# A change to a kernel

A Trainium2 kernel in Tile for eight cores. Each change is traced through the code before it is run; then its result is given, and at the end why.

## The inputs

From the reference program:

~~~python
D_MODEL = 1024
BATCH = 1
SEQ = 256
DEPTH = 1
DEC_BATCH = 1
DEC_SEQ = 1024
PAST_LEN = 128
N_META = 16
ATTN_WIDTH = D_MODEL // 2
POOL_WIDTH = D_MODEL // 2
MIX_WIDTH = ATTN_WIDTH + POOL_WIDTH
N_ATTN_HEADS = 4
ATTN_DV = ATTN_WIDTH // N_ATTN_HEADS
ATTN_DQK = ATTN_DV // 2
QK_COLS = N_ATTN_HEADS * 2 * ATTN_DQK
POOL_WINDOWS = (2, 4, 8, 16)
N_POOL_GROUPS = len(POOL_WINDOWS)
POOL_GROUP = POOL_WIDTH // N_POOL_GROUPS
IN_COLS = 2 * QK_COLS + ATTN_WIDTH + POOL_WIDTH
D_FF = 2816
N_BUCKETS = 32
MAX_DISTANCE = 128
Q_BLOCK = 128
EPS = 1e-6
kernel_name = "hymba_diffattn_pool_macaron_encoder"
_drawn_inputs = setup_float32
def setup_float32(seed: int = 0) -> dict:
    key = jax.random.key(0)
    ks = jax.random.split(key, 32)
    f32 = jnp.float32
    def nrm(k, shape, scale):
        return jax.random.normal(k, shape, f32) * scale
    def gain(k, shape):
        return 1.0 + 0.02 * jax.random.normal(k, shape, f32)
    return {
        "x_prompt": nrm(ks[0], (BATCH, SEQ, D_MODEL), 1.0),
        "x_sample": nrm(ks[1], (DEC_BATCH, DEC_SEQ, D_MODEL), 1.0),
        "meta_tokens": nrm(ks[2], (N_META, D_MODEL), 1.0),
        "rel_bias_table": nrm(ks[3], (N_BUCKETS, N_ATTN_HEADS), 0.5),
        "norm_ffn1": gain(ks[4], (DEPTH, D_MODEL)),
        "ffn1_w_gate": nrm(ks[5], (DEPTH, D_MODEL, D_FF), D_MODEL ** -0.5),
        "ffn1_w_up": nrm(ks[6], (DEPTH, D_MODEL, D_FF), D_MODEL ** -0.5),
        "ffn1_w_down": nrm(ks[7], (DEPTH, D_FF, D_MODEL), D_FF ** -0.5),
        "norm_mix": gain(ks[8], (DEPTH, D_MODEL)),
        "w_in": nrm(ks[9], (DEPTH, D_MODEL, IN_COLS), D_MODEL ** -0.5),
        "lambda_q1": nrm(ks[10], (DEPTH, ATTN_DQK), 0.1),
        "lambda_k1": nrm(ks[11], (DEPTH, ATTN_DQK), 0.1),
        "lambda_q2": nrm(ks[12], (DEPTH, ATTN_DQK), 0.1),
        "lambda_k2": nrm(ks[13], (DEPTH, ATTN_DQK), 0.1),
        "subln_gain": gain(ks[14], (DEPTH, ATTN_DV)),
        "pool_w": nrm(ks[15], (DEPTH, N_POOL_GROUPS, POOL_GROUP, POOL_GROUP), POOL_GROUP ** -0.5),
        "pool_scale": 1.0 + 0.1 * jax.random.normal(ks[16], (DEPTH, POOL_WIDTH), f32),
        "w_out": nrm(ks[17], (DEPTH, MIX_WIDTH, D_MODEL), MIX_WIDTH ** -0.5),
        "norm_ffn2": gain(ks[18], (DEPTH, D_MODEL)),
        "ffn2_w_gate": nrm(ks[19], (DEPTH, D_MODEL, D_FF), D_MODEL ** -0.5),
        "ffn2_w_up": nrm(ks[20], (DEPTH, D_MODEL, D_FF), D_MODEL ** -0.5),
        "ffn2_w_down": nrm(ks[21], (DEPTH, D_FF, D_MODEL), D_FF ** -0.5),
        "norm_final": gain(ks[22], (D_MODEL,)),
    }
def setup_float32(seed=0):
    import zlib
    import numpy as np
    out = dict(_drawn_inputs(seed))
    spreads = {}
    factors = {'norm_ffn1': 5.617,
     'norm_mix': 2.991,
     'lambda_q1': 200.0,
     'subln_gain': 119.135,
     'norm_ffn2': 25.93,
     'norm_final': 22.502,
     'lambda_q2': 64.0,
     'lambda_k2': 33.496,
     'pool_scale': 7.147}
    for name, (base, spread) in spreads.items():
        noise = np.random.default_rng([zlib.crc32(name.encode()), seed]).standard_normal(out[name].shape)
        drawn = base * np.exp(spread * noise) if base else spread * noise
        out[name] = __import__('jax').numpy.asarray(drawn.astype(out[name].dtype))
    for name, factor in factors.items():
        out[name] = (out[name] * factor).astype(out[name].dtype)
    return out
def setup_inputs():
    return {k: jnp.asarray(v).astype(jnp.bfloat16) for k, v in setup_float32(0).items()}
~~~

## The kernel

This version passes the check below.

~~~python
import math
import numpy as np
import concourse.bass as bass
import concourse.tile as tile
from concourse import mybir
from concourse.replica_groups import get_hbm_peer
BF = mybir.dt.bfloat16
FH = mybir.dt.float16
F32 = mybir.dt.float32
AF = mybir.ActivationFunctionType
ALU = mybir.AluOpType
PSUM = bass.MemoryType.PSUM
CORES8 = ("core_a", "core_b", "hbm")
GROUPS = [list(range(8))]
EPS = 1e-6
LNEXP = "natural_log_exp_and_others"
SILU = "silu_and_others"
NR = 162
NQ = 160
NLINE = 2304
MSCALE = 2.0 ** -6
def input_shard_spec():
    return {
        "x_sample": (None, ("core_a", "core_b"), None),
        "x_prompt": (None, ("core_a", "core_b"), None),
        "meta_tokens": (("core_a", "core_b"), None),
        "ffn1_w_gate": (None, None, "hbm"),
        "ffn1_w_up": (None, None, "hbm"),
        "ffn1_w_down": (None, "hbm", None),
    }
def _bucket(rel):
    ret = np.where(rel > 0, 16, 0)
    n = np.abs(rel)
    nf = np.maximum(n, 1).astype(np.float32)
    large = 8 + (np.log(nf / np.float32(8)) / np.float32(math.log(16.0)) * np.float32(8)).astype(np.int32)
    large = np.minimum(large, 15)
    return ret + np.where(n < 8, n, large)
def _onehot():
    rel = np.arange(NLINE) - 1039
    b = _bucket(rel)
    return (b[None, :] == np.arange(32)[:, None]).astype(np.float32)
def _counts():
    out = np.zeros((8, 4, NQ), np.float32)
    for r in range(8):
        for g, w in enumerate((2, 4, 8, 16)):
            for base, n, length, lo in ((16 + 128 * r, 128, 1040, 0), (16 + 32 * r, 32, 272, 128)):
                pos = base + np.arange(n)
                c = np.clip(pos + w // 2, 0, length) - np.clip(pos - w // 2, 0, length)
                out[r, g, lo:lo + n] = 1.0 / c
    return out.reshape(8, 4 * NQ)
def kernel(tc, ins, outs):
    nc = tc.nc
    act, dve, pe, pool, sp = nc.scalar, nc.vector, nc.tensor, nc.gpsimd, nc.sync
    DOWN = 0.5 / MSCALE
    with tc.tile_pool(name="const", bufs=1) as cp, tc.tile_pool(name="gu", bufs=8) as gup, tc.tile_pool(
        name="dn", bufs=4
    ) as dnp, tc.tile_pool(name="work", bufs=1) as wk, tc.tile_pool(name="rot", bufs=2) as rot, tc.tile_pool(
        name="psO", bufs=2, space=PSUM
    ) as pO, tc.tile_pool(name="psS", bufs=2, space=PSUM) as pS, tc.tile_pool(name="psA", bufs=2, space=PSUM) as pA:
        def bank(pool_):
            return pool_.tile([128, 512], F32, name="bk", tag="t")
        def quads(pool_):
            return pool_.tile([128, 4, 128], F32, name="bk4", tag="t")
        def two():
            return pS.tile([128, 2, 512], F32, name="bk2", tag="t")
        ms_cm = tc.manual_schedule(engines={mybir.EngineType.PE, mybir.EngineType.DVE, mybir.EngineType.Activation, mybir.EngineType.Pool})
        ms_cm.__enter__()
        xs = wk.tile([128, 2, 1024], BF, name="xs", tag="hall")
        xp = wk.tile([68, 1024], BF, name="xp", tag="xp0")
        vecs = cp.tile([38, 128], BF, name="vecs")
        sp.dma_start(out=xs[:], in_=ins["x_sample"][0].rearrange("(s p) f -> p s f", s=2))
        act.dma_start(out=vecs[0:8, :], in_=ins["norm_ffn1"][0].rearrange("(k p) -> k p", p=128))
        for i, q in enumerate((act, pool)):
            sp.dma_start(out=xp[34 * i:34 * i + 32, :], in_=ins["x_prompt"][0][32 * i:32 * i + 32, :])
            q.dma_start(out=xp[34 * i + 32:34 * i + 34, :], in_=ins["meta_tokens"][2 * i:2 * i + 2, :])
        act.preload_act_table_set(LNEXP)
        def load_w(nm, c, n=256):
            t = gup.tile([128, 8, 256], BF, name="w", tag="w")
            ld = sp.dma_start(out=t[:, :, 0:n], in_=ins[nm][0].rearrange("(k p) f -> p k f", p=128)[:, :, c * 256:c * 256 + n])
            return t, ld
        def load_gu(pref, c, n=256):
            return [load_w(pref + nm, c, n) for nm in ("_w_gate", "_w_up")]
        def load_dn2(c):
            t = dnp.tile([128, 22, 256], BF, name="wd", tag="wd")
            ld = sp.dma_start(out=t[:], in_=ins["ffn2_w_down"][0].rearrange("(f p) d -> p f d", p=128)[:, :, c * 256:(c + 1) * 256])
            return t, ld
        gu1 = [load_gu("ffn1", c) for c in range(4)]
        idb = cp.tile([128, 128], BF, name="idb")
        pool.memset(idb[:], 1.0)
        pool.affine_select(out=idb[:], in_=idb[:], pattern=[[-1, 128]], compare_op=ALU.is_equal, fill=0.0, base=0, channel_multiplier=1)
        pid = pool.partition_id()
        par_p = pid % 2
        par_d = dve.partition_id() % 2
        idr = cp.tile([128, 128], FH, name="idr")
        pool.memset(idr[:], 1.0)
        pool.affine_select(out=idr[:], in_=idr[:], pattern=[[1, 128]], compare_op=ALU.is_equal, fill=0.0, base=-127, channel_multiplier=1)
        ones = cp.tile([128, 128], BF, name="ones")
        dve.memset(ones[:], 1.0)
        onef = cp.tile([1, 1], F32, name="onef")
        dve.memset(onef[:], 1.0)
        epsc = cp.tile([128, 1], F32, name="epsc")
        dve.memset(epsc[:], EPS)
        G1, G2, G3, G4, GS, GP = 0, 8, 16, 24, 32, 33
        oneh = nc.inline_tensor(_onehot().astype(np.float32), name="bucket_onehot")
        cnts = nc.inline_tensor(_counts(), name="pool_counts")
        tab = cp.tile([32, 4], BF, name="tab")
        pool.dma_start(out=tab[:], in_=ins["rel_bias_table"][:, :])
        oh = wk.tile([32, 1472], BF, name="oh", tag="recv")
        pool.dma_start(out=oh[:, 0:1168], in_=oneh[:, bass.ds(pid * (-128) + 896, 1168)])
        pool.dma_start(out=oh[:, 1168:1472], in_=oneh[:, bass.ds(pid * (-32) + 992, 304)])
        vec2 = cp.tile([30, 128], BF, name="vec2")
        o = 0
        for name, n in (("norm_mix", 8), ("norm_ffn2", 8), ("norm_final", 8), ("subln_gain", 1), ("pool_scale", 4)):
            src = ins[name][:] if len(ins[name].shape) == 1 else ins[name][0]
            pool.dma_start(out=vec2[o:o + n, :], in_=src.rearrange("(k p) -> k p", p=128))
            o += n
        lamv = cp.tile([128, 4, 64], BF, name="lamv")
        for i, nm in enumerate(("lambda_q1", "lambda_k1", "lambda_q2", "lambda_k2")):
            pool.dma_start(out=lamv[:, i, :], in_=ins[nm][:, :].to_broadcast([128, 64]))
        rc = cp.tile([128, 4, NQ], F32, name="rc")
        pool.dma_start(out=rc[:].rearrange("p g t -> p (g t)"), in_=cnts[bass.ds(pid, 1), :].to_broadcast([128, 4 * NQ]))
        pw = cp.tile([128, 4, 128], BF, name="pw")
        pool.dma_start(out=pw[:], in_=ins["pool_w"][0].rearrange("g c d -> c g d"))
        psc = cp.tile([128, 512], BF, name="psc")
        pool.dma_start(out=psc[:], in_=ins["pool_scale"][:, :].to_broadcast([128, 512]))
        pws = cp.tile([128, 4, 128], FH, name="pws")
        npws = wk.tile([128, 4, 128], FH, name="npws", tag="ptmp")
        gv = cp.tile([128, 38], F32, name="gv")
        gs8 = cp.tile([128, 1], F32, name="gs8")
        def rms_scale(pss, n, name, scaled=True):
            lg = wk.tile([128, n], F32, name="lg" + name, tag="rm")
            act.activation(lg[:], pss, AF.Ln, bias=epsc[:], scale=1.0 / 1024)
            rs = wk.tile([128, n], F32, name="rs" + name, tag="rs")
            ex = act.activation(rs[:], lg[:], AF.Exp, scale=-0.5)
            if not scaled:
                return rs, None, ex
            rm = wk.tile([128, n], F32, name="rm" + name, tag="rm")
            dve.tensor_scalar(out=rm[:], in0=rs[:], scalar1=MSCALE, scalar2=None, op0=ALU.mult)
            return rs, rm, ex
        def ffn_up(src, n, chunks, stats, emit_m, fp, ko=range(8), nf=22, ahead=lambda: None):
            f = 0
            scales = None
            last = None
            for (wg, wu), cols in chunks:
                for j in range(cols // 128):
                    ps = [bank((pO, pA)[f % 2])[:, 0:n] for _ in range(2)]
                    order = [(k, i) for k in ko for i in range(2)] if scales is None else [(k, i) for i in range(2) for k in ko]
                    for k, i in order:
                        pe.matmul(ps[i], lhsT=(wg, wu)[i][0][:, k, j * 128:(j + 1) * 128], rhs=src[:, k], start=k == ko[0], stop=k == ko[-1])
                    if scales is None:
                        scales = stats()
                    if f == nf - 1:
                        ahead()
                    t1 = fp.tile([128, n], F32, name="t1")
                    t2 = fp.tile([128, n], F32, name="t2")
                    sg = fp.tile([128, n], F32, name="sg")
                    dve.tensor_tensor(out=t1[:], in0=ps[0], in1=scales[0][:], op=ALU.mult)
                    last = act.activation(sg[:], t1[:], AF.Silu)
                    dve.tensor_tensor(out=t2[:], in0=ps[1], in1=scales[1][:], op=ALU.mult)
                    emit_m(f, t2, sg)
                    f += 1
            with tc.issue_after(last.ins):
                act.preload_act_table_set(LNEXP)
        N2 = 2 * NR
        xT = wk.tile([128, 8, 2, NR], BF, name="xT", tag="big0")
        xg = wk.tile([128, 8, N2], FH, name="xg", tag="big1")
        sqx = wk.tile([128, 8, N2], BF, name="sqx", tag="h1")
        m = wk.tile([128, 11, 2, NR], FH, name="m", tag="m")
        warm = bank(pO)
        for _ in range(36):
            pe.matmul(warm[:, 0:128], lhsT=ones[:], rhs=ones[:], start=True, stop=True)
        pv = warm[:, 128:256].bitcast(BF)
        pe.transpose(pv[:, 0:8], vecs[0:8, :], idb[0:8, 0:8])
        dve.tensor_copy(gv[:, 0:8], pv[:, 0:8])
        f1_cm = tc.tile_pool(name="f1", bufs=2)
        f1 = f1_cm.__enter__()
        if True:
            pts = []
            banks = [t.bitcast(BF) for t in (two()[:, 0, :], two()[:, 0, :], bank(pA)[:])]
            for k0, k1 in ((0, 3), (3, 6), (6, 8)):
                pt = banks[len(pts)][:, 0:6 * NR].rearrange("p (k s t) -> p k s t", k=3, s=2)
                for k in range(k0, k1):
                    for i in range(2):
                        pe.transpose(pt[:, k - k0, i, 0:128], xs[:, i, k * 128:(k + 1) * 128], idb[:])
                for k in range(k0, k1):
                    pe.transpose(pt[:, k - k0, :, 128:NR], xp[:, k * 128:(k + 1) * 128], idb[0:68, 0:68])
                for k in range(k0, k1):
                    dve.tensor_scalar(out=xg[:, k, :], in0=pt[:, k - k0].rearrange("p s t -> p (s t)"), scalar1=gv[:, G1 + k:G1 + k + 1], scalar2=None, op0=ALU.mult)
                act.activation(sqx[:, k0:k1, :], pt[:, 0:k1 - k0].rearrange("p k s t -> p k (s t)"), AF.Square)
                pts.append((pt, k0, k1))
            def stats1():
                pt, k0, k1 = pts.pop()
                act.activation(xT[:, k0:k1], pt[:, 0:k1 - k0], AF.Copy)
                pss = bank(pA)[:, 0:N2]
                for k in range(8):
                    pe.matmul(pss, lhsT=ones[:], rhs=sqx[:, k, :], start=k == 0, stop=k == 7)
                rs, rm, ex = rms_scale(pss, N2, "1")
                act.preload_act_table_set(SILU)
                return rs, rm
            def side_vecs():
                pv2 = two()[:, 0, :].bitcast(BF)
                pe.transpose(pv2[:, 0:29], vec2[0:29, :], idb[0:29, 0:29])
                dve.tensor_copy(gv[:, 8:37], pv2[:, 0:29])
                dve.tensor_scalar(out=gs8[:], in0=gv[:, GS:GS + 1], scalar1=0.8, scalar2=None, op0=ALU.mult)
            lsb = wk.tile([4, 1472], BF, name="lsb", tag="hall")
            lineS = nc.dram_tensor("bias_line_s", [4, 1168], BF)
            lineP = nc.dram_tensor("bias_line_p", [4, 304], BF)
            def side_line():
                for i in range(0, 1472, 1024):
                    n = min(1024, 1472 - i)
                    pl = two()
                    for j in range(0, n, 512):
                        nn = min(512, n - j)
                        pe.matmul(pl[0:4, j // 512, 0:nn], lhsT=tab[:], rhs=oh[:, i + j:i + j + nn], start=True, stop=True)
                    dve.tensor_copy(lsb[:, i:i + n], pl[0:4].rearrange("p b j -> p (b j)")[:, 0:n])
                pool.dma_start(out=lineS[:, :], in_=lsb[:, 0:1168])
                pool.dma_start(out=lineP[:, :], in_=lsb[:, 1168:1472])
            Wr = cp.tile([128, 4, 1040], BF, name="Wr")
            Wpr = cp.tile([128, 272], BF, name="Wpr")
            coef = cp.tile([128, 2], F32, name="coef")
            epso = cp.tile([128, 1], F32, name="epso")
            def lambda_work():
                lp = cp.tile([128, 2, 64], F32, name="lp")
                lsum = cp.tile([128, 2], F32, name="lsum")
                lam = cp.tile([128, 3], F32, name="lam")
                dve.tensor_tensor(out=lp[:], in0=lamv[:, 0::2, :], in1=lamv[:, 1::2, :], op=ALU.mult)
                dve.tensor_reduce(out=lsum[:], in_=lp[:], axis=mybir.AxisListType.X, op=ALU.add)
                le = cp.tile([128, 2], F32, name="le")
                act.activation(le[:], lsum[:], AF.Exp)
                dve.scalar_tensor_tensor(out=lam[:, 0:1], in0=le[:, 0:1], scalar=0.2, in1=le[:, 1:2], op0=ALU.add, op1=ALU.subtract)
                act.activation(lam[:, 2:3], lam[:, 0:1], AF.Abs)
                dve.tensor_scalar(out=lam[:, 1:2], in0=lam[:, 2:3], scalar1=1.0, scalar2=None, op0=ALU.add)
                dve.reciprocal(out=coef[:, 0:1], in_=lam[:, 1:2])
                dve.scalar_tensor_tensor(out=coef[:, 1:2], in0=lam[:, 0:1], scalar=-1.0, in1=coef[:, 0:1], op0=ALU.mult, op1=ALU.mult)
                dve.tensor_tensor(out=pws[:], in0=pw[:], in1=psc[:].rearrange("p (g d) -> p g d", g=4), op=ALU.mult)
                dve.tensor_scalar(out=npws[:], in0=pws[:], scalar1=-1.0, scalar2=None, op0=ALU.mult)
                dve.scalar_tensor_tensor(out=epso[:], in0=coef[:, 0:1], scalar=EPS, in1=coef[:, 0:1], op0=ALU.mult, op1=ALU.mult)
            dn1, dn2 = [], []
            win, wvp = {}, []
            def load_wvp(i):
                t = dnp.tile([128, 8, 512], BF, name="wvp", tag="wd")
                wvp.append(t)
                return sp.dma_start(out=t[:], in_=ins["w_in"][0].rearrange("(k p) f -> p k f", p=128)[:, :, i * 512:(i + 1) * 512])
            def chunks1():
                for c in range(6):
                    if c < 4:
                        yield gu1[c], 256
                    else:
                        yield gu1[c], 256 if c < 5 else 128
                    if c == 0:
                        for pt, k0, k1 in pts:
                            act.activation(xT[:, k0:k1], pt[:, 0:k1 - k0], AF.Copy)
                        for i in range(2):
                            t = dnp.tile([128, 11, 512], BF, name="wd1", tag="wd")
                            sp.dma_start(out=t[:], in_=ins["ffn1_w_down"][0].rearrange("(f p) d -> p f d", p=128)[:, :, i * 512:(i + 1) * 512])
                            dn1.append(t)
                        gu1.append(load_gu("ffn1", 4))
                    if c == 2:
                        side_vecs()
                    if c == 3:
                        side_line()
                    if c == 1:
                        gu1.append(load_gu("ffn1", 5, 128))
                    if c >= 2:
                        for i in {2: (2, 3), 3: (0, 1)}.get(c, ()):
                            win[i] = load_w("w_in", i)[0]
                        if c == 4:
                            load_wvp(2)
            def emit_m1(f, t2, sg):
                for i, off in ((0, par_d * NR), (1, NR - par_d * NR)):
                    dve.tensor_tensor(out=m[:, f, i, :], in0=t2[:, bass.ds(off, NR)], in1=sg[:, bass.ds(off, NR)], op=ALU.mult)
            begun = []
            def down(ps, d, i, fs):
                for f in fs:
                    pe.matmul(ps, lhsT=dn1[d // 4][:, f, d % 4 * 128:d % 4 * 128 + 128], rhs=m[:, f, i, :], start=f == 0, stop=f == 10)
            def ahead1():
                for d in range(2):
                    begun.append(bank(pA)[:, 0:NR])
                    down(begun[d], d, 1, range(10))
            ffn_up(xg, N2, chunks1(), stats1, emit_m1, f1, nf=11, ahead=ahead1)
        f1_cm.__exit__(None, None, None)
        h1 = wk.tile([128, 8, NR], F32, name="h1", tag="h1")
        ug = wk.tile([128, 8, NR], FH, name="ug", tag="ug")
        xch = wk.tile([128, 8, NR], F32, name="xch", tag="xch")
        recv = wk.tile([128, 8, NR], F32, name="recv", tag="recv")
        r2 = wk.tile([128, 8, NR], F32, name="r2", tag="h2")
        with tc.collective(replica_groups=GROUPS, shared_outs=[recv[:]], sems=4, alternate_barrier_sems=True) as cc:
            for d in range(8):
                ps = bank((pA, pO)[d % 2])[:, 0:NR] if d > 1 else begun[d]
                down(ps, d, 1, range(11) if d > 1 else (10,))
                xc = act.activation(xch[:, d, :], ps, AF.Copy, scale=DOWN)
                if d == 3:
                    xcp = xc
                    lambda_work()
            for arm in tc.SwitchCoreId([mybir.EngineType.Pool], n=128):
                peer = get_hbm_peer(arm.pa)
                for i in range(4):
                    cc.remote_dma(
                        recv[:, 2 * i:2 * i + 2, :], xch[:, 2 * i:2 * i + 2, :], remote_sem=cc.sems[i],
                        pid=peer.peer_pid, routing_id=peer.peer_routing_id, dma_engine_mask=peer.peer_dma_mask,
                    )
            for i in range(4):
                cc.wait_inc(cc.sems[i], 16, acquire=[recv[:, 2 * i:2 * i + 2, :]])
        radds = []
        for i in range(4):
            sl = slice(2 * i, 2 * i + 2)
            radds.append(pool.tensor_tensor(out=r2[:, sl, :], in0=recv[:, sl, :], in1=xT[:, sl, bass.ds(par_p, 1), :].squeeze(2), op=ALU.add))
        pss = bank(pA)[:, 0:NR]
        sqs = []
        sqh = wk.tile([128, 8, NR], BF, name="sqh", tag="xch2")
        def sum_squares(d):
            pe.matmul(pss, lhsT=ones[:], rhs=sqs[d], start=d == 0, stop=d == 7)
        for d in range(8):
            ps = bank((pO, pA)[d % 2])[:, 0:NR]
            down(ps, d, 0, range(11))
            dve.scalar_tensor_tensor(out=h1[:, d, :], in0=ps, scalar=DOWN, in1=r2[:, d, :], op0=ALU.mult, op1=ALU.add)
            dve.tensor_scalar(out=ug[:, d, :], in0=h1[:, d, :], scalar1=gv[:, G2 + d:G2 + d + 1], scalar2=None, op0=ALU.mult)
            sq = sqh[:, d, :]
            act.activation(sq, h1[:, d, :], AF.Square)
            sqs.append(sq)
            if d >= 2:
                sum_squares(d - 2)
        def hold(ld, ins_):
            tc.add_manual_dep(ld.ins, ins_.ins.name, mybir.DependencyInfo(mybir.DependencyClass.Sync, mybir.DependencyReason.DATA), reason="prefetch behind the exchange")
        hold(sp.dma_start(out=Wr[:], in_=bass.AP(lineS, 0, [[1, 128], [1168, 4], [1, 1040]])), xcp)
        for b in range(4):
            hold(sp.dma_start(out=Wpr[32 * b:32 * b + 32, :], in_=bass.AP(lineP, (3 - b) * 304, [[1, 32], [1, 272]])), xcp)
        hold(load_wvp(3), xc)
        def load_wo(j):
            t = dnp.tile([128, 8, 512], BF, name="wo", tag="wd")
            wo.append(t)
            return sp.dma_start(out=t[:], in_=ins["w_out"][0].rearrange("(k p) f -> p k f", p=128)[:, :, j * 512:(j + 1) * 512])
        wo, gu2 = [], []
        def prefetch(c, after):
            gu2.append(load_gu("ffn2", c))
            for _, ld in gu2[c]:
                hold(ld, after)
        prefetch(0, xc)
        hold(load_wo(0), xc)
        kT = [wk.tile([128, 2, 128], FH, name=f"kT{i}") for i in range(2)]
        kpT = wk.tile([128, 4, 34], FH, name="kpT")
        qT = wk.tile([128, 4, NQ], FH, name="qT")
        vsp = wk.tile([128, 2, 512], FH, name="vsp", tag="xp0")
        vs, vp = vsp[:, 0, :], vsp[0:34, 1, :]
        pT = wk.tile([128, 4, NR], FH, name="pT")
        hsrc = wk.tile([128, 4, 34], FH, name="hsrc")
        kall = wk.tile([128, 2, 8, 2, 128], FH, name="kall", tag="big0")
        kpall = wk.tile([128, 8, 4, 34], FH, name="kpall", tag="m")
        vall = wk.tile([128, 8, 512], FH, name="vall", tag="big1")
        vpt = wk.tile([128, 2, 512], FH, name="vpt", tag="xp1")
        vma = wk.tile([16, 512], FH, name="vma")
        hall = wk.tile([128, 10, 4, 34], FH, name="hall", tag="hall")
        dve.memset(hall[:, 9], 0.0)
        cx_cm = tc.collective(replica_groups=GROUPS, shared_outs=[kall[:], kpall[:], vall[:], vpt[:], vma[:], hall[:, 1:9]], sems=8)
        cx = cx_cm.__enter__()
        def gather(i, dst, src, pat):
            cx.remote_dma_broadcast_einops(dst, src, remote_sem=cx.sems[i], repeat=pat)
            cx.wait_inc(cx.sems[i], 16, acquire=[dst])
        def proj(ps, i, n):
            for k in range(8):
                pe.matmul(ps, lhsT=win[i // 2][:, k, i % 2 * 128:i % 2 * 128 + 128], rhs=ug[:, k, 0:n], start=k == 0, stop=k == 7)
        kb = [two() for _ in range(2)]
        ph = [kb[h // 2][:, h % 2, 0:NR] for h in range(4)]
        for k in range(7):
            for h in range(4):
                pe.matmul(ph[h], lhsT=win[2 + h // 2][:, k, h % 2 * 128:h % 2 * 128 + 128], rhs=ug[:, k, :], start=k == 0, stop=False)
            if k in (1, 3):
                sum_squares(6 + k // 2)
        rs2, _, _ = rms_scale(pss, NR, "2", False)
        for h in range(4):
            pe.matmul(ph[h], lhsT=win[2 + h // 2][:, 7, h % 2 * 128:h % 2 * 128 + 128], rhs=ug[:, 7, :], start=False, stop=True)
        for i in range(2):
            dve.tensor_tensor(out=kpT[:, 2 * i:2 * i + 2, :], in0=kb[i][:, :, 128:NR], in1=rs2[:, 128:NR].unsqueeze(1).to_broadcast([128, 2, 34]), op=ALU.mult)
        gather(0, kpall[:], kpT[:], "R p h t -> S p R h t")
        for i in range(2):
            dve.tensor_tensor(out=kT[i][:], in0=kb[i][:, :, 0:128], in1=rs2[:, 0:128].unsqueeze(1).to_broadcast([128, 2, 128]), op=ALU.mult)
            gather(1 + i, kall[:, i], kT[i][:], "R p h t -> S p R h t")
        pc = bank(pA)
        rsc = wk.tile([128, 2], F32, name="rsc")
        for h in range(4):
            pk = bank(pO)
            proj(pk[:, 0:NQ], h, NQ)
            dve.scalar_tensor_tensor(out=qT[:, h, ::-1], in0=pk[:, 0:NQ], scalar=0.125, in1=rs2[:, 0:NQ], op0=ALU.mult, op1=ALU.mult)
            if h == 0:
                pe.matmul(pc[:, 0:1], lhsT=rs2[0:1, 0:128], rhs=onef[:], start=True, stop=True)
                pe.matmul(pc[0:34, 1:2], lhsT=rs2[0:1, 128:NR], rhs=onef[:], start=True, stop=True)
                rcp = dve.tensor_copy(rsc[:, 0:1], pc[:, 0:1])
                dve.tensor_copy(rsc[0:34, 1:2], pc[0:34, 1:2])
        hold(load_wo(1), rcp)
        def project_v(n, c0):
            pvv = bank(pA)
            for k in range(8):
                pe.matmul(pvv[0:n, :], lhsT=ug[:, k, c0:c0 + n], rhs=wvp[0][:, k, :], start=k == 0, stop=k == 7)
            return pvv
        def send_v(i, pvv):
            t, n = ((vs, 128), (vp, 34))[i]
            done = act.activation(t[0:n, :], pvv[0:n, :], AF.Copy, scale=rsc[0:n, i:i + 1])
            if i == 0:
                gather(6, vall[:], vs, "R p f -> S p R f")
                prefetch(1, done)
                return
            for j in range(2):
                gather(3 + j, vpt[:, j, :], vp[16 * j:16 * j + 16, :], "R p f -> S (R p) f")
            gather(5, vma[:], vp[32:34, :], "R p f -> S (R p) f")
        mix = wk.tile([128, 8, NQ], FH, name="mix")
        pooled = wk.tile([128, 4, NQ], FH, name="pooled")
        h2 = wk.tile([128, 8, NQ], F32, name="h2", tag="h2")
        xg2 = wk.tile([128, 8, NQ], FH, name="xg2", tag="ug")
        sq2 = wk.tile([128, 8, NQ], BF, name="sq2", tag="xch2")
        gated = []
        with tc.tile_pool(name="att", bufs=2) as at:
            Lm = at.tile([128, 2, 4, 16], F32, name="Lm", bufs=1)
            mmin = at.tile([128, 2, 4], F32, name="mmin", bufs=1)
            class Item:
                def __init__(self, h):
                    self.h, self.P, self.S = h, [None, None], [None, None]
                    self.s = at.tile([128, 2], F32, name="s")
                    self.n = 2 if h == 1 else 1
                def mm(self, cs=range(2)):
                    if self.h is None:
                        S = two()
                        self.S = [S, S]
                        for c in range(2):
                            r = slice(64 * c, 64 * c + 64)
                            for h in range(4):
                                b = 32 * (3 - h)
                                pe.matmul(S[b:b + 32, c, 16:272].rearrange("p (r j) -> p r j", r=8), lhsT=qT[r, h, 0:32], rhs=kpall[r, :, h, 0:32], start=True, stop=True, tile_position=(64 * c, b))
                                pe.matmul(S[b:b + 32, c, 0:16], lhsT=qT[r, h, 0:32], rhs=kpall[r, :, h, 32:34], start=True, stop=True, tile_position=(64 * c, b))
                        for h in range(4):
                            for c in range(2):
                                r = slice(64 * c, 64 * c + 64)
                                pe.matmul(S[:, c, 288 + 16 * h:304 + 16 * h], lhsT=qT[r, h, 32:160], rhs=kpall[r, :, h, 32:34], start=True, stop=True)
                        return
                    for c in cs:
                        r = slice(64 * c, 64 * c + 64)
                        self.S[c] = two()
                        for b in range(2):
                            pe.matmul(self.S[c][:, b, :].rearrange("p (r j) -> p r j", r=4), lhsT=qT[r, self.h, 32:160], rhs=kall[r, self.h // 2, 4 * b:4 * b + 4, self.h % 2, :], start=True, stop=True)
                def soft(self, c):
                    S, h = self.S[c], self.h
                    L = at.tile([128, 1040], F32, name="L")
                    mm = at.tile([128, 2], F32, name="mm")
                    self.P[c] = at.tile([128, 1040], FH, name=f"P{c}")
                    if h is None:
                        if c == 0:
                            for i in range(2):
                                dve.scalar_tensor_tensor(out=Lm[:, i], in0=S[:, i, 288:352].rearrange("p (h j) -> p h j", h=4), scalar=-1.0, in1=Wr[:, :, 0:16], op0=ALU.mult, op1=ALU.subtract)
                            dve.tensor_reduce(out=mmin[:], in_=Lm[:], axis=mybir.AxisListType.X, op=ALU.min)
                        dve.tensor_tensor_reduce(out=L[:, 0:272], in0=S[:, c, 0:272], in1=Wpr[:], scale=-1.0, scalar=3.0e38, op0=ALU.add, op1=ALU.min, accum_out=mm[:, 0:1])
                        sc = at.tile([128, 2], F32, name="sc")
                        P = self.P[c]
                        act.activation(P[:, 0:256].rearrange("p (j r q) -> p r j q", j=2, r=8), L[:, 16:272].rearrange("p (r j q) -> p r j q", j=2, r=8), AF.Exp, bias=mm[:, 0:1], scale=-1.0, accum_out=sc[:, 0:1])
                        act.activation(P[:, 256:272], L[:, 0:16], AF.Exp, bias=mm[:, 0:1], scale=-1.0, accum_out=sc[:, 1:2])
                        self.sc = getattr(self, "sc", []) + [sc]
                        return
                    dve.tensor_copy(L[:, 0:16], Lm[:, c, h, :])
                    dve.tensor_tensor_reduce(out=L[:, 16:1040], in0=S[:].rearrange("p b j -> p (b j)"), in1=Wr[:, h, 16:1040], scale=-1.0, scalar=mmin[:, c, h:h + 1], op0=ALU.add, op1=ALU.min, accum_out=mm[:, 1:2])
                    act.activation(self.P[c][:], L[:], AF.Exp, bias=mm[:, 1:2], scale=-1.0, accum_out=self.s[:, c:c + 1])
                def diags(self):
                    if self.h is None:
                        for c in range(2):
                            dve.tensor_tensor(out=self.s[:, c:c + 1], in0=self.sc[c][:, 0:1], in1=self.sc[c][:, 1:2], op=ALU.add)
                    self.dg = []
                    al = at.tile([128, 2], F32, name="al")
                    dve.reciprocal(out=al[:], in_=self.s[:])
                    for c in range(2):
                        t = at.tile([128, 128], FH, name=f"dg{c}")
                        dve.tensor_scalar(out=t[:], in0=idr[:], scalar1=al[:, c:c + 1], scalar2=coef[:, c:c + 1], op0=ALU.mult, op1=ALU.mult)
                        self.dg.append(t)
                def turn(self, grp):
                    if grp == 0:
                        self.aT = at.tile([128, 9, 128], FH, name="aT") if self.h is not None else at.tile([128, 3, 128], FH, name="aTp", bufs=1)
                    groups = [[(0, 128), (128, 128), (256, 16)], [], []] if self.h is None else [
                        [(16 + 128 * i, 128) for i in range(4)], [(16 + 128 * i, 128) for i in range(4, 8)], [(0, 16)]]
                    bl = groups[grp]
                    if not bl:
                        return
                    b0 = 4 * grp
                    if grp == 2:
                        self.po = quads(pO)
                        pa = self.po[:, 2:3]
                    else:
                        pa = (getattr(self, "pa0", None) if grp == 0 else None) or quads(pA)
                    for i, (lo, n) in enumerate(bl):
                        for c in range(2):
                            pe.matmul(pa[0:n, i, :], lhsT=self.P[c][:, lo:lo + n], rhs=self.dg[c][:], start=c == 0, stop=c == 1)
                    full = sum(1 for _, n in bl if n == 128)
                    for i0, i1, n in ((0, full, 128), (full, len(bl), 16)):
                        if i1 > i0:
                            src, dst = pa[0:n, i0:i1, :], self.aT[0:n, b0 + i0:b0 + i1, :]
                            if grp == 1:
                                self.evac1 = lambda src=src, dst=dst: dve.tensor_copy(dst, src)
                            else:
                                act.activation(dst, src, AF.Copy)
                def values(self):
                    po = self.po
                    first = None
                    if self.h is None:
                        for h in range(4):
                            for j in range(2):
                                i = pe.matmul(po[:, 0, 32 * h:32 * h + 32], lhsT=vpt[:, j, h * 128:(h + 1) * 128], rhs=self.aT[:, j, 32 * h:32 * h + 32], start=j == 0, stop=False)
                                first = first or i
                            pe.matmul(po[:, 0, 32 * h:32 * h + 32], lhsT=vma[:, h * 128:(h + 1) * 128], rhs=self.aT[0:16, 2, 32 * h:32 * h + 32], start=False, stop=True)
                    else:
                        h = self.h
                        for b in range(8):
                            i = pe.matmul(po[:, 0, :], lhsT=vall[:, b, h * 128:(h + 1) * 128], rhs=self.aT[:, b, :], start=b == 0, stop=False)
                            first = first or i
                        pe.matmul(po[:, 0, :], lhsT=vma[:, h * 128:(h + 1) * 128], rhs=self.aT[0:16, 8, :], start=False, stop=True)
                    return first
                def keep(self, n):
                    self.pa0 = quads(pA)
                    for _ in range(n):
                        pe.matmul(self.pa0[:, 0, :], lhsT=ones[:], rhs=ones[:], start=True, stop=True)
                def square(self):
                    n = self.n
                    self.sq = at.tile([128, 2, 128], BF, name="sqo", bufs=1)
                    act.activation(self.sq[:, 0:n, :], self.po[:, 0:n, :], AF.Square)
                def norm(self):
                    n = self.n
                    pe.matmul(self.po[:, 2:2 + n, :], lhsT=ones[:], rhs=self.sq[:, 0:n, :], start=True, stop=True)
                def scale(self):
                    n = self.n
                    self.rs = at.tile([128, 2, 128], F32, name="rso", bufs=1)
                    act.activation(self.rs[:, 0:n, :], self.po[:, 2:2 + n, :], AF.Ln, bias=epso[:], scale=1.0 / 128)
                    act.activation(self.rs[:, 0:n, :], self.rs[:, 0:n, :], AF.Exp, scale=-0.5)
                def mixed(self):
                    po, rs = self.po, self.rs
                    dve.scalar_tensor_tensor(out=mix[:, self.h, 0:128], in0=po[:, 0, :], scalar=gs8[:], in1=rs[:, 0, :], op0=ALU.mult, op1=ALU.mult)
                    if self.n == 2:
                        a, b = (t.rearrange("p (h i) -> p h i", h=4) for t in (po[:, 1, :], rs[:, 1, :]))
                        dve.scalar_tensor_tensor(out=mix[:, 0:4, 128:160], in0=a, scalar=gs8[:], in1=b, op0=ALU.mult, op1=ALU.mult)
            pks = []
            def pool_projection(gs):
                if 0 in gs:
                    pks.append(bank(pO)[:, 0:3 * NR].rearrange("p (g t) -> p g t", g=3))
                else:
                    pks.append(bank(pA)[:, 0:NR].unsqueeze(1))
                for g in gs:
                    for k in range(8):
                        pe.matmul(pks[g // 3][:, g % 3, :], lhsT=wvp[1][:, k, g * 128:(g + 1) * 128], rhs=ug[:, k, :], start=k == 0, stop=k == 7)
            def pool_send():
                dve.tensor_tensor(out=pT[:, 0:3, :], in0=pks[0], in1=rs2[:].unsqueeze(1).to_broadcast([128, 3, NR]), op=ALU.mult)
                dve.tensor_tensor(out=pT[:, 3:4, :], in0=pks[1], in1=rs2[:].unsqueeze(1), op=ALU.mult)
                for a, b in ((0, 0), (8, 120), (16, 128), (24, 152)):
                    pool.tensor_copy(hsrc[:, :, a:a + 8], pT[:, :, b:b + 8])
                sent = pool.tensor_copy(hsrc[:, :, 32:34], pT[:, :, 160:162])
                gather(7, hall[:, 1:9], hsrc[:], "R p g t -> S p R g t")
                return sent
            def end_exchange():
                cx_cm.__exit__(None, None, None)
            def pool_branch():
                st = wk.tile([128, 4, 192], F32, name="st", tag="xch")
                pool.tensor_copy(st[:, :, 8:136], pT[:, :, 0:128])
                pool.tensor_copy(st[:, :, 152:184], pT[:, :, 128:160])
                pool.tensor_copy(hall[:, 0, :, 8:16].rearrange("p g (r m) -> p g r m", r=4), hall[:, 5:9, :, 32:34].rearrange("p r g m -> p g r m"))
                pool.tensor_copy(hall[:, 0, :, 24:32], hall[:, 0, :, 8:16])
                for a, d, b in ((0, 0, 8), (136, 2, 0), (144, 0, 24), (184, 2, 16)):
                    pool.tensor_copy(st[:, :, a:a + 8], hall[:, bass.ds(pid + d, 1), :, b:b + 8].squeeze(1))
                cs, width = st, 192
                for g, w in enumerate((2, 4, 8, 16)):
                    half = w // 2
                    nw = width - half
                    nx = wk.tile([128, 4, 192], F32, name=f"pl{g}", tag=("recv", "pl1")[g % 2])
                    pool.tensor_tensor(out=nx[:, g:4, 0:nw], in0=cs[:, g:4, 0:nw], in1=cs[:, g:4, half:half + nw], op=ALU.add)
                    cs, width = nx, nw
                    pool.tensor_tensor(out=pooled[:, g, 0:128], in0=nx[:, g, 8 - half:136 - half], in1=rc[:, g, 0:128], op=ALU.mult)
                    pool.tensor_tensor(out=pooled[:, g, 128:160], in0=nx[:, g, 152 - half:184 - half], in1=rc[:, g, 128:160], op=ALU.mult)
            def pool_mix(b):
                if True:
                    pg = quads(pA)
                    for i in range(2):
                        o = pg[:, 2 * i:2 * i + 2, :].rearrange("p a b -> p (a b)")[:, 0:NQ]
                        pe.matmul(o, lhsT=npws[:, 2 * b + i, :], rhs=pT[:, 2 * b + i, 0:NQ], start=True, stop=False)
                        pe.matmul(o, lhsT=pws[:, 2 * b + i, :], rhs=pooled[:, 2 * b + i, :], start=False, stop=True)
                    act.activation(mix[:, 4 + 2 * b:6 + 2 * b, :], pg[:].rearrange("p (i a) b -> p i (a b)", i=2)[:, :, 0:NQ], AF.Copy)
            acc = {}
            def w_out(ks, ds, first, last):
                for d in ds:
                    for k in ks:
                        pe.matmul(acc[d], lhsT=wo[d // 4][:, k, d % 4 * 128:d % 4 * 128 + 128], rhs=mix[:, k, :], start=first and k == ks[0], stop=last and k == ks[-1])
            def add(src, d, n, base):
                dve.tensor_tensor(out=h2[:, d:d + n, :], in0=src, in1=base[:, d:d + n, 0:NQ], op=ALU.add)
            items = [Item(None)] + [Item(h) for h in range(4)]
            items[0].mm()
            items[1].mm((0,))
            pvp = project_v(34, 128)
            items[0].soft(0)
            items[0].soft(1)
            send_v(1, pvp)
            items[1].mm((1,))
            items[1].soft(0)
            items[2].mm((0,))
            items[0].diags()
            pvs = project_v(128, 0)
            items[1].soft(1)
            send_v(0, pvs)
            items[2].mm((1,))
            items[0].turn(0)
            for i in range(1, 5):
                prev, cur = items[i - 1] if i > 1 else None, items[i]
                nxt = items[i + 1] if i < 4 else None
                if nxt:
                    nxt.soft(0)
                cur.diags()
                if i == 2:
                    sent = pool_send()
                    end_exchange()
                    pool_branch()
                    prefetch(2, sent)
                    for j in range(2):
                        dn2.append(load_dn2(j))
                        hold(dn2[j][1], sent)
                    prefetch(3, sent)
                    items[4].mm((0,))
                if prev:
                    prev.norm()
                if i == 4:
                    prev.scale()
                    prev.mixed()
                cur.turn(0)
                cur.turn(1)
                if 1 < i < 4:
                    prev.scale()
                cur.turn(2)
                if i == 1:
                    items[3].mm((0,))
                    pool_projection(range(3))
                if nxt:
                    nxt.soft(1)
                if i == 1:
                    items[3].mm((1,))
                    pool_projection((3,))
                if i == 2:
                    items[4].mm((1,))
                if i == 2:
                    items[0].po = cur.po[:, 1:2]
                    items[0].values()
                if i == 3:
                    nxt.keep(10)
                cur.evac1()
                if i == 4:
                    w_out((2,), range(4), False, False)
                    pool_mix(0)
                cur.values()
                cur.square()
                if i == 2:
                    nxt.keep(8)
                if 1 < i < 4:
                    prev.mixed()
                if i == 3:
                    accs = [two() for _ in range(2)]
                    acc.update({d: accs[d // 2][:, d % 2, 0:NQ] for d in range(4)})
                    w_out((0, 1), range(4), True, False)
            pool_mix(1)
            cur.norm()
            w_out((4, 5, 6, 7), range(4), False, False)
            cur.scale()
            cur.mixed()
            def finish(d, n=2, odd=pool):
                act.activation(xg2[:, d, :], h2[:, d, :], AF.Copy, scale=gv[:, G3 + d:G3 + d + 1])
                odd.tensor_scalar(out=xg2[:, d + 1, :], in0=h2[:, d + 1, :], scalar1=gv[:, G3 + d + 1:G3 + d + 2], scalar2=None, op0=ALU.mult)
                act.activation(sq2[:, d:d + n, :], h2[:, d:d + n, :], AF.Square)
            w_out((3,), range(4), False, True)
            late = bank(pO)
            acc.update({4: late[:, 0:NQ], 5: late[:, NQ:2 * NQ], 6: bank(pA)[:, 0:NQ], 7: bank(pA)[:, 0:NQ]})
            w_out((0, 1, 2, 4, 5, 6, 7, 3), (4, 5, 6, 7), True, True)
            for b in range(2):
                add(accs[b][:, :, 0:NQ], 2 * b, 2, h1)
                finish(2 * b)
            add(late[:, 0:2 * NQ].rearrange("p (b t) -> p b t", b=2), 4, 2, h1)
            finish(4, 2, dve)
            for d in (6, 7):
                add(acc[d].unsqueeze(1), d, 1, h1)
            finish(6, 2, dve)
        m2 = wk.tile([128, 22, NQ], FH, name="m2", tag="m")
        HG = NQ // 2
        with tc.tile_pool(name="fin", bufs=2) as fp:
            ys = [fp.tile([HG, 1026], BF, name=f"ys{g}", bufs=1) for g in range(2)]
            ya = [wk.tile([HG, 8, 1026], BF, name=f"ya{g}", tag=f"big{g}") for g in range(2)]
            cc_cm = tc.collective(replica_groups=GROUPS, shared_outs=[ya[0][:], ya[1][:]], sems=8)
            cc = cc_cm.__enter__()
            nb = 0
            extra = []
            def chunks2():
                for c in range(11):
                    if c == 0:
                        for nm in ("ffn2_w_gate", "ffn2_w_up"):
                            t = fp.tile([128, 8, 256], BF, name="w4" + nm, bufs=1)
                            extra.append((t, sp.dma_start(out=t[:], in_=ins[nm][0].rearrange("(k p) f -> p k f", p=128)[:, :, 1024:1280])))
                        gu2.append(extra)
                    elif c + 4 < 11:
                        gu2.append(load_gu("ffn2", c + 4))
                    if c in (7, 8):
                        dn2.append(load_dn2(c - 5))
                        hold(dn2[c - 5][1], m2s[2 * c - 2])
                    yield gu2[c], 256
            m2s = []
            def emit_m2(f, t2, sg):
                m2s.append(dve.tensor_tensor(out=m2[:, f, :], in0=t2[:], in1=sg[:], op=ALU.mult))
            def stats2():
                pss = two()[:, 0, 0:NQ]
                for n, d in enumerate(KORD):
                    pe.matmul(pss, lhsT=ones[:], rhs=sq2[:, d, :], start=n == 0, stop=n == 7)
                rs3, rm3, ex = rms_scale(pss, NQ, "3")
                act.preload_act_table_set(SILU)
                return rs3, rm3
            KORD = range(8)
            ffn_up(xg2, NQ, chunks2(), stats2, emit_m2, fp, KORD)
            def back(g, d, z, sq, ssn):
                nonlocal nb
                pt = tails[g][0:HG, 0, :].bitcast(BF)[:, d % 2 * 128:d % 2 * 128 + 128]
                pe.transpose(pt, z[:], idb[:])
                pe.matmul(ssn[0:HG, 0:1], lhsT=sq[:], rhs=ones[:, 0:1], start=d == 0, stop=d == 7)
                dve.tensor_copy(ys[g][:, 128 * d:128 * d + 128], pt)
                lo, hi = ({3: (0, 512), 5: (512, 768), 7: (768, 1026)}, {1: (0, 256), 3: (256, 512), 5: (512, 768), 6: (768, 896), 7: (896, 1026)})[g].get(d, (0, 0))
                if d == 7:
                    lg = rot.tile([HG, 1], F32, name="lgx")
                    act.activation(lg[:], ssn[0:HG, :], AF.Ln, bias=epsc[0:HG], scale=1.0 / 1024)
                    rs = rot.tile([HG, 1], F32, name="rsx")
                    act.activation(rs[:], lg[:], AF.Exp, scale=-0.5)
                    dve.tensor_copy(ys[g][:, 1024:1025], rs[:])
                    dve.tensor_tensor(out=ys[g][:, 1025:1026], in0=rs[:], in1=ys[g][:, 1024:1025], op=ALU.subtract)
                if hi:
                    cc.remote_dma_broadcast_einops(ya[g][:, :, lo:hi], ys[g][:, lo:hi], remote_sem=cc.sems[nb], repeat="R p f -> S p R f")
                    cc.wait_inc(cc.sems[nb], 16, acquire=[ya[g][:, :, lo:hi]])
                    nb += 1
            rsas, tails = {}, []
            def out_rows(g, pairs):
                t = ya[g]
                if g not in rsas:
                    rsas[g] = fp.tile([HG, 8], F32, name="rsa")
                    dve.tensor_tensor(out=rsas[g][:], in0=t[:, :, 1024], in1=t[:, :, 1025], op=ALU.add)
                rsa = rsas[g]
                os_ = outs[1][0].rearrange("(r p) f -> p r f", p=128)
                op_ = outs[0][0].rearrange("(r p) f -> p r f", p=32)
                for q in pairs:
                    for r in (2 * q, 2 * q + 1):
                        e = "VVVAVAVV"[r]
                        if e == "A":
                            act.activation(t[:, r, 0:1024], t[:, r, 0:1024], AF.Copy, scale=rsa[:, r:r + 1])
                        else:
                            (dve if e == "V" else pool).tensor_scalar(out=t[:, r, 0:1024], in0=t[:, r, 0:1024], scalar1=rsa[:, r:r + 1], scalar2=None, op0=ALU.mult)
                    rr = slice(2 * q, 2 * q + 2)
                    if g == 1 and q == 0:
                        for r in (0, 1):
                            sp.dma_start(out=os_[80:128, r, :], in_=t[0:48, r, 0:1024])
                            sp.dma_start(out=op_[:, r, :], in_=t[48:80, r, 0:1024])
                    elif g == 0:
                        sp.dma_start(out=os_[0:80, rr, :], in_=t[:, rr, 0:1024])
                    else:
                        sp.dma_start(out=os_[80:128, rr, :], in_=t[0:48, rr, 0:1024])
                        sp.dma_start(out=op_[:, rr, :], in_=t[48:80, rr, 0:1024])
            pend = []
            for g in range(2):
                c0 = HG * g
                tails.append(two())
                ssn = tails[g][:, 1, 0:1]
                for d in range(8):
                    ps = bank((pO, pA)[d % 2])
                    for f in range(22):
                        pe.matmul(ps[:, 0:HG], lhsT=dn2[d // 2][0][:, f, d % 2 * 128:d % 2 * 128 + 128], rhs=m2[:, f, c0:c0 + HG], start=f == 0, stop=f == 21)
                    h3 = fp.tile([128, HG], F32, name="h3", bufs=4)
                    dve.scalar_tensor_tensor(out=h3[:], in0=ps[:, 0:HG], scalar=DOWN, in1=h2[:, d, c0:c0 + HG], op0=ALU.mult, op1=ALU.add)
                    sq = fp.tile([128, HG], BF, name="sqf", bufs=4)
                    act.activation(sq[:], h3[:], AF.Square)
                    z = fp.tile([128, HG], BF, name="z", bufs=4)
                    dve.tensor_scalar(out=z[:], in0=h3[:], scalar1=gv[:, G4 + d:G4 + d + 1], scalar2=None, op0=ALU.mult)
                    pend.append((g, d, z, sq, ssn))
                    if len(pend) > 1:
                        back(*pend.pop(0))
                    if g == 1 and d in (3, 4, 5):
                        out_rows(0, ((1, 2, 0)[d - 3],))
            back(*pend.pop(0))
            cc_cm.__exit__(None, None, None)
            out_rows(0, (3,))
            out_rows(1, range(4))
            ms_cm.__exit__(None, None, None)
~~~

## The check

Each version is built for the chip and then run in the instruction-level simulator with its race detector on. The run must end, and the outputs must be finite and agree with the reference within bounds. A version can fail by a data race, a semaphore race, a deadlock, NaN or inf, wrong values, a read of memory that it has not written, or a refusal by the build. The simulator fills memory that was never written with NaN and refuses most reads of bytes that still belong to an earlier tile. Tile gives a tile its slot at its first write; tiles of one tag take their slots in the order in which the code first writes them, while other ready work may be reordered; a deadlock over slots is found when the kernel is built.

## Change 1, to the kernel above

~~~diff
--- before.py
+++ after.py
@@ -143,7 +143,11 @@
             last = None
             for (wg, wu), cols in chunks:
                 for j in range(cols // 128):
-                    ps = [bank((pO, pA)[f % 2])[:, 0:n] for _ in range(2)]
+                    if nf == 22 and f % 3 == 2:
+                        wide = two()
+                        ps = [wide[:, i, 0:n] for i in range(2)]
+                    else:
+                        ps = [bank((pO, pA)[f % (3 if nf == 22 else 2)])[:, 0:n] for _ in range(2)]
                     order = [(k, i) for k in ko for i in range(2)] if scales is None else [(k, i) for i in range(2) for k in ko]
                     for k, i in order:
                         pe.matmul(ps[i], lhsT=(wg, wu)[i][0][:, k, j * 128:(j + 1) * 128], rhs=src[:, k], start=k == ko[0], stop=k == ko[-1])
@@ -717,30 +721,23 @@
                 if d == 7:
                     lg = rot.tile([HG, 1], F32, name="lgx")
                     act.activation(lg[:], ssn[0:HG, :], AF.Ln, bias=epsc[0:HG], scale=1.0 / 1024)
-                    rs = rot.tile([HG, 1], F32, name="rsx")
-                    act.activation(rs[:], lg[:], AF.Exp, scale=-0.5)
-                    dve.tensor_copy(ys[g][:, 1024:1025], rs[:])
-                    dve.tensor_tensor(out=ys[g][:, 1025:1026], in0=rs[:], in1=ys[g][:, 1024:1025], op=ALU.subtract)
+                    act.activation(ys[g][:, 1024:1026].bitcast(F32), lg[:], AF.Exp, scale=-0.5)
                 if hi:
                     cc.remote_dma_broadcast_einops(ya[g][:, :, lo:hi], ys[g][:, lo:hi], remote_sem=cc.sems[nb], repeat="R p f -> S p R f")
                     cc.wait_inc(cc.sems[nb], 16, acquire=[ya[g][:, :, lo:hi]])
                     nb += 1
-            rsas, tails = {}, []
+            tails = []
             def out_rows(g, pairs):
                 t = ya[g]
-                if g not in rsas:
-                    rsas[g] = fp.tile([HG, 8], F32, name="rsa")
-                    dve.tensor_tensor(out=rsas[g][:], in0=t[:, :, 1024], in1=t[:, :, 1025], op=ALU.add)
-                rsa = rsas[g]
                 os_ = outs[1][0].rearrange("(r p) f -> p r f", p=128)
                 op_ = outs[0][0].rearrange("(r p) f -> p r f", p=32)
                 for q in pairs:
                     for r in (2 * q, 2 * q + 1):
                         e = "VVVAVAVV"[r]
                         if e == "A":
-                            act.activation(t[:, r, 0:1024], t[:, r, 0:1024], AF.Copy, scale=rsa[:, r:r + 1])
+                            act.activation(t[:, r, 0:1024], t[:, r, 0:1024], AF.Copy, scale=t[:, r, 1024:1026].bitcast(F32))
                         else:
-                            (dve if e == "V" else pool).tensor_scalar(out=t[:, r, 0:1024], in0=t[:, r, 0:1024], scalar1=rsa[:, r:r + 1], scalar2=None, op0=ALU.mult)
+                            (dve if e == "V" else pool).tensor_scalar(out=t[:, r, 0:1024], in0=t[:, r, 0:1024], scalar1=t[:, r, 1024:1026].bitcast(F32), scalar2=None, op0=ALU.mult)
                     rr = slice(2 * q, 2 * q + 2)
                     if g == 1 and q == 0:
                         for r in (0, 1):
~~~

### Trace

1. The diff, hunk by hunk.
 - `ffn_up`: for `nf == 22`, each f now picks among three sources. `f % 3 == 0` uses `bank(pO)` twice, 1 uses `bank(pA)` twice, and 2 uses one `two()` tile of pS, with `ps[i] = wide[:, i, 0:n]`.
 - `back`, d == 7: `rsx` and the two bf16 halves are gone. One ACT Exp writes `ys[g][:, 1024:1026].bitcast(F32)`.
 - `rsas, tails = {}, []` becomes `tails = []`.
 - `out_rows`: the `rsa` tile and its add are gone. The row scale is `t[:, r, 1024:1026].bitcast(F32)`, used by ACT and DVE.

2. Which calls take the new branch? The first FFN passes `nf=11`, so the condition is false and the index is `f % 2`, as before. The second call, `ffn_up(xg2, NQ, chunks2(), stats2, emit_m2, fp, KORD)`, keeps the default 22. There `f % 3` in the else branch is only 0 or 1, which indexes `(pO, pA)` legally. The first FFN is untouched.

3. Banks: pO has 2 slots of one bank, pA 2 of one, and pS 2 of two, which makes 8. No PSUM tile grows. `wide[:, i, 0:160]` takes 640 bytes of a 2048-byte bank, with i selecting the bank. Could `start` of ps[1] clear the bits of ps[0]? The Trainium skill (PSUM) says that a first matmul clears its own 2 KiB bank only, and the two groups lie in different banks. That closes it.

4. Do the pS slots circulate without a cycle? First writes in code order: `accs[0]` slot 0, `accs[1]` slot 1, then `pss` of `stats2` slot 0 (called after the f = 0 matmuls), f=2 slot 1, f=5 slot 0, f=8 slot 1, f=11 slot 0, f=14 slot 1, f=17 slot 0, f=20 slot 1, `tails[0]` slot 0, `tails[1]` slot 1.
 - First trips: `pss` needs `add(accs[0]...)`, and f=2 needs `add(accs[1]...)`. Both are DVE work written before `ffn_up`, and their matmuls precede it too.
 - f=5 needs the Ln that reads `pss`. That Ln precedes the scales used at f=0, so nothing later in PE order is required.
 - Middle: f=11 reuses the slot of f=5, whose readers are the DVE t1 and t2 of f=5, emitted long before.
 - Last: f=21 goes to pO, after f=18. `tails[0]` follows f=17, and `tails[1]` follows f=20. Its first write comes in `back(1, 0, ...)`, after all eight `back(0, d)`.
 Every slot wait points backwards.

5. pO and pA: f=0 takes two pO slots, whose earlier holders are `late` and the last item's `po`; `add(late...)` and `mixed` read them earlier. f=1 takes the pA slots of `acc[6]` and `acc[7]`, read by `add` before. f=3 reuses the f=0 banks after t1 and t2 of f=0, which depend only on `stats2`, already issued on PE. The down loop's `bank((pO, pA)[d % 2])` then follows f=21 in pO and f=19 in pA. No wait looks forward.

6. Could DVE read `wide` bank 0 while PE writes it? With scales known, the order is i outer: all k of bank 0, then bank 1. t1 reads bank 0 after its stop matmul while PE may write bank 1. The Trainium skill (PSUM) states that different banks do not collide. The next writer of the slot waits for release of the whole tile, thus for t2 as well. No collision.

7. Is the fp32 view legal? `ys` rows have 1026 bf16, or 2052 bytes; columns 1024:1026 start at byte 2048, a multiple of 4, and span 4 bytes: shape [80, 1]. The partition step is 513 fp32 words. For `ya`, row r starts at 2052·r + 2048: 2048 for r=0, 8204 for r=3, 16412 for r=7, all multiples of 4. The partition step is 8208 bytes, or 2052 words. ACT writing fp32 to SBUF is ordinary, and the [P,1] fp32 scale serves both engines: `activation` scale and `tensor_scalar` scalar1.

8. Who writes these bytes before they are sent? Element 1024 and element 1025 both lie in the 4-byte Exp output, so neither is left unwritten. The sends at d == 7 cover `(768, 1026)` for g=0 and `(896, 1026)` for g=1, after the Exp in code; the dependency is on `ys[g]` bytes. DVE's copy of 896:1024 touches other bytes. The eight sends, 3 plus 5, use `cc.sems[0..7]` unchanged.

9. Does the transfer alter the bits? Both ends are bf16, so it is a copy without a cast. The low half of an fp32 is an arbitrary pattern: bits 14..7 all ones occur about once in 256, so over 1280 values a few bf16 NaN-looking halves are likely. Do they ever enter arithmetic? `back` does no arithmetic on them; `out_rows` reads columns 0:1024 as bf16 and the pair only as fp32. The output DMAs take 0:1024. A finite check on raw bf16 of a DMA would object, but no printed line shows one. This stays as the residual doubt.

10. Removed `rsa`: its add ordered all row scales before use on DVE. Now each reader in `out_rows` reads 1024:1026 itself, and `cc.wait_inc(..., acquire=[ya[g][:, :, lo:hi]])` of the last send covers those columns for every row. ACT rows 3 and 5 already depended on acquired columns 0:1024. In-place output 0:1024 never overlaps the scale bytes, so no later row is disturbed.

11. Values: previously rs was rounded to bf16 plus a bf16 remainder; now full fp32 arrives, so accuracy does not fall. `tails` remains a list, appended once per g. No other use of `rsas` remains.

12. Weighing: slots circulate, banks stay separate, the views are aligned and fully written. The riskiest new access is `t[:, r, 1024:1026].bitcast(F32)`, closed by the acquire over `lo:hi` ending at 1026. What remains is a NaN check on the carried halves, unsupported by printed lines. The forecast is a pass.

Verdict before the run: it passes the check (chance of passing: 80 in 100).

### Result

The version produced NaN or inf.

~~~text
concourse.bass_interp.WorkerFailure: Worker process crashed during simulation: 5 (exit code 1)
Worker 5 raised bass_rust.NonfiniteError: ys1_2106 has 1 nan elements, 0.009615384615384616%
~~~

## Trying a fix

Step 9 found it as its residual doubt. The single NaN of `ys1_2106`, on worker 5, is 0.009615384615384616% of 10400 elements: 80 rows by the 130 columns of send `(896, 1026)`. A repair must send the bits as fp32; both sends at `d == 7` need it.

~~~diff
--- before.py
+++ after.py
@@ -724,6 +724,7 @@
                     act.activation(ys[g][:, 1024:1026].bitcast(F32), lg[:], AF.Exp, scale=-0.5)
                 if hi:
-                    cc.remote_dma_broadcast_einops(ya[g][:, :, lo:hi], ys[g][:, lo:hi], remote_sem=cc.sems[nb], repeat="R p f -> S p R f")
-                    cc.wait_inc(cc.sems[nb], 16, acquire=[ya[g][:, :, lo:hi]])
+                    dst = ya[g][:, :, lo:hi].bitcast(F32)
+                    cc.remote_dma_broadcast_einops(dst, ys[g][:, lo:hi].bitcast(F32), remote_sem=cc.sems[nb], repeat="R p f -> S p R f")
+                    cc.wait_inc(cc.sems[nb], 16, acquire=[dst])
                     nb += 1
             tails = []
~~~

Every `lo` and `hi` is even and the row steps of 1026 elements halve to 513, so the views divide exactly. Each fp32 word takes its exponent from the odd column, a finite bf16, or is the scale itself, so no word is NaN. Bytes, the eight semaphores and their counts of 16 stay. New risks are a refusal of the three-dimensional `bitcast` as a shared destination, or a check that follows the tile's own dtype; both look small. Chance of passing: 84 in 100.

The patched version passed the check.

The run confirms that both sides of a send may be viewed as fp32 and that the check then passes; the patched version was not run on a chip. The patch only quiets the check: the sends carry the same bytes under the same eight counts of 16, and nothing of the change is given up. "A repair must send the bits as fp32" is too strict: two finite bf16 parts, as before the change, also serve.

## Why change 1 failed

The rule comes from the message and the patched run together: the simulator rejects a NaN in the source that such a send reads, as its access types it. Before the change, `ys[g][:, 1024:1026]` held a rounded `rs` and its remainder, both finite bf16, so the same bf16 send was accepted.

The Trainium skill (DMA) describes a plain copy as a memcpy, with a cast when dtypes differ; here both ends are bf16, and `out_rows` reads the pair only as fp32. On a chip the bits would arrive unchanged, and only the checker objects.

The trace in hindsight. Step 9 went wrong in its weighing. It expected "a few bf16 NaN-looking halves", then set this aside because "no printed line shows" a check on a DMA. It assumed that a copy's operand is not tested, although the check fails a version for NaN, and the send is printed with a bf16 operand, `ys[g][:, lo:hi]`. About 1280 × 127/32768, near 5 halves, made it the main risk instead of a residual doubt; step 12 repeated the error. The patched version changes only those views, and passes.

Step 7 gives the partition step of `ya` as 8208 bytes; 8 × 1026 is 8208 elements, so 16416 bytes or 4104 fp32 words. The alignment finding survives this. The PSUM findings of steps 3 to 6 agree with the code.

To carry over. When fp32 bits are packed into a bf16 tile, check the dtype under which every later access, copies and sends included, names those bytes: in this simulator a low half typed as bf16 can count as NaN.
